# A change to a kernel

A Trainium2 kernel in raw Bass. Each change is traced through the code before it is run; then its result is given, and at the end why.

## The inputs

From the reference program:

~~~python
D_MODEL = 1024
BATCH = 1
SEQ = 256
DEPTH = 1
GRID_W = 64
CTX_LEN = 256
N_DA_HEADS = 4
DA_HEAD_DIM = 64
DA_V_DIM = 2 * DA_HEAD_DIM
QK_WIDTH = N_DA_HEADS * 2 * DA_HEAD_DIM
ATTN_WIDTH = N_DA_HEADS * DA_V_DIM
N_FOURIER_GROUPS = 4
FOURIER_GROUP_DIM = 128
FOURIER_WIDTH = N_FOURIER_GROUPS * FOURIER_GROUP_DIM
MIX_WIDTH = ATTN_WIDTH + FOURIER_WIDTH
IN_PROJ_WIDTH = 2 * QK_WIDTH + ATTN_WIDTH + FOURIER_WIDTH
ROPE_THETA = 10000.0
ROPE_AXIS_DIM = DA_HEAD_DIM // 2
Q_BLOCK = 128
N_GROUPS = 4
EXPERTS_PER_GROUP = 8
N_EXPERTS = N_GROUPS * EXPERTS_PER_GROUP
TOP_K = 2
D_EXPERT = 512
MOE_BLOCK = 128
N_MOD = 6
EPS = 1e-6
DEPTH_2 = 2
N_MIXERS = 4
D_FF = 2816
REL_BUCKETS = 32
REL_MAX_DIST = 2048
REL_HEADS = 8
A_HEADS = 8
A_HEAD_DIM = D_MODEL // A_HEADS
IDX_HEADS = 8
IDX_DIM = 64
TOPK_MAX = 256
A_SPLITS = (D_MODEL, 2 * D_MODEL, 3 * D_MODEL,
            3 * D_MODEL + IDX_HEADS * IDX_DIM,
            3 * D_MODEL + IDX_HEADS * IDX_DIM + IDX_DIM)
def setup_inputs(seed=0):
    out = dict(first_inputs(seed))
    for name, value in second_inputs(seed + 1).items():
        if name != "x":
            out[name + "_2"] = value
    return out
def setup_inputs(seed=0):
    import zlib
    import numpy as np
    out = dict(_drawn_inputs(seed))
    spreads = {}
    factors = {'g_mix_norm': 2.755,
     'lambda_q1': 3.524,
     'lambda_k1': 5.768,
     'g_subln': 3.322,
     'b_router_group': 5.204,
     'b_router_expert': 5.559,
     'b_b_in_2': 3.993,
     'b_ln_g_2': 3.439,
     'b_ln_b_2': 8.0,
     'g_ffn_norm': 3.057,
     'b_b_sp_2': 3.297}
    for name, (base, spread) in spreads.items():
        noise = np.random.default_rng([zlib.crc32(name.encode()), seed]).standard_normal(out[name].shape)
        drawn = base * np.exp(spread * noise) if base else spread * noise
        out[name] = __import__('jax').numpy.asarray(drawn.astype(out[name].dtype))
    for name, factor in factors.items():
        out[name] = (out[name] * factor).astype(out[name].dtype)
    return out
~~~

## The kernel

This version passes the check below. Parts that the changes do not touch are left out, as marked.

~~~python
import math
from contextlib import ExitStack
import numpy as np
import concourse.bass as bass
from concourse import mybir
ALU = mybir.AluOpType
ACT = mybir.ActivationFunctionType
F32 = mybir.dt.float32
F32R = mybir.dt.float32r
AX_X = mybir.AxisListType.X
P = 128
D = 1024
KT = D // P
T = 256
TT = T // P
CTX = 256
EPS = 1e-6
UW = 256
RING = 4
SPLIT = 3
FRONT = 20
# ... lines 22 to 28 stand in the diff
FF = 2816
FFC = FF // UW
# ... lines 31 to 39 left out
CONSTS = {}
_at = 0
# ... lines 42 to 48 stand in the diff
FIRST = CONSTS["ones"][1]
# ... lines 50 to 53 left out
U_MOE = U_OUT + 4
U_F = [U_MOE]
# ... lines 56 to 62 left out
C_F = [i * FFC for i in range(4)]
C_H = [0, FFC, 2 * FFC, 3 * FFC + 12]
# ... lines 65 to 77 left out
def constants():
    c = np.zeros((P, NCONST), np.float64)
    def put(name, a):
        lo, _ = CONSTS[name]
        c[:a.shape[0], lo:lo + a.shape[1]] = a
# ... lines 83 to 102 left out
        lo = CONSTS["dft_cos"][0] + t * T
        c[:, lo:lo + T] = cn[t * P:(t + 1) * P]
        lo = CONSTS["dft_sin"][0] + t * T
# ... lines 106 to 109 left out
    for t in range(TT):
        lo = CONSTS["causal"][0] + t * T
# ... lines 112 to 119 left out
        sel[32 * g, 2 * g] = sel[32 * g + 1, 2 * g + 1] = 1.0
# ... lines 121 to 127 stand in the diff
    return c.astype(np.float32)
def build(nc, x, c, ctx, c_ctx, w_ada, b_ada, g_mix_norm, g_ffn_norm, w_in, lambda_q1, lambda_k1,
# ... lines 130 to 134 left out
    with stack:
        def sb(name, shape, dt=F32):
            return stack.enter_context(nc.sbuf_tensor(name, shape, dt))
        def sem(name):
            return stack.enter_context(nc.semaphore(name))
        ring = sb("ring", [P, RING, KT * UW])
        xT = sb("xT", [P, KT, T])
        scr_at = nc.sbuf_base
        scr = sb("scr", [P, KT * T])
        hT = scr[:, :].rearrange("p (k t) -> p k t", k=KT)
        split_at = nc.sbuf_base
        w_hi, w_lo = sb("w_hi", [P, SPLIT, KT * UW], F32R), sb("w_lo", [P, SPLIT, KT * UW], F32R)
# ... lines 147 to 150 left out
        hid_hi, hid_lo = sb("hid_hi", [P, 2, 2, T], F32R), sb("hid_lo", [P, 2, 2, T], F32R)
        gated_at = nc.sbuf_base
        gated = sb("gated", [P, 6 * 512])
# ... lines 154 to 157 left out
        arena = sb("arena", [P, 18432])
        ex_ring = nc.alloc_sbuf_tensor_at("ex_ring", [P, 2 * SPLIT, EX_UNIT], F32, offset=split_at)
        h2 = nc.alloc_sbuf_tensor_at("h2", [P, TT, KT, P], F32, offset=h_at)
        acc = stack.enter_context(nc.psum_tensor("acc", [P, KT, T], F32))
        wk = stack.enter_context(nc.psum_tensor("wk", [P, 4, 512], F32))
        accf = acc[:, :, :].rearrange("p k t -> p (k t)")
# ... lines 164 to 167 left out
        ident, ones, rot, flip = const("ident"), const("ones"), const("rot"), const("flip")
# ... lines 169 to 175 left out
        before, slots = const("before"), const("slots")
        blocks, within = const("blocks"), const("within")
        used = [0]
        def area(n, at=None):
            if at is None:
                at = used[0]
                used[0] += n
            assert at + n <= 18432, (at, n)
            return arena[:, at:at + n]
# ... lines 185 to 193 left out
        g_fin2 = cols[:, 120:128]
# ... lines 195 to 211 left out
        eps_col = sm(1)
# ... lines 213 to 222 left out
        unit_done = sem("unit_done")
        consts_in, rows_in, x_in, ctx_in = sem("consts_in"), sem("rows_in"), sem("x_in"), sem("ctx_in")
        side_in = sem("side_in")
# ... lines 226 to 231 stand in the diff
        reldist_sb, reldist_out = sem("reldist_sb"), sem("reldist_out")
# ... lines 233 to 237 left out
        sq_ready, ss_ready, std_ready = sem("sq_ready"), sem("ss_ready"), sem("std_ready")
        h_scaled, h_shifted = sem("h_scaled"), sem("h_shifted")
        sum_ready, gate_scaled, y_done = sem("sum_ready"), sem("gate_scaled"), sem("y_done")
        u_ready, ffg_ready, rstd_ready = sem("u_ready"), sem("ffg_ready"), sem("rstd_ready")
# ... lines 242 to 255 left out
        resid_ready, bank_whole = sem("resid_ready"), sem("bank_whole")
# ... lines 257 to 260 left out
        h2_ps, h2_ready, rank_ps, rank_ready = sem("h2_ps"), sem("h2_ready"), sem("rank_ps"), sem("rank_ready")
# ... lines 262 to 270 stand in the diff
# ... lines 271 to 280 left out
# ... lines 281 to 287 stand in the diff
# ... lines 288 to 321 left out
        a_own, s_own = arena[:, 7048:7056], arena[:, 7056:7064]
# ... lines 323 to 337 stand in the diff
        slot_gate = sb("slot_gate", [P, 2])
# ... lines 339 to 349 left out
        def ex_slot(s, j, p):
            lo = s % 2 * EX_UNIT
            return ex_home(3 * p + s // 2, j)[:, lo:lo + EX_UNIT]
        rank = gated[:, 2816:2880].rearrange("p (t e) -> p t e", t=TT)
        r_rank = gated[:, 2816:2880].rearrange("p (t e) -> p e t", t=TT)
# ... lines 355 to 366 left out
        bias = area(3072).rearrange("p (h j) -> p h j", h=8)
# ... lines 368 to 390 left out
        parts = const("parts")
        stB = sm(64)
# ... lines 393 to 404 left out
# ... lines 405 to 410 stand in the diff
# ... lines 411 to 446 left out
        def wide_of(view, lo, half):
# ... lines 448 to 454 stand in the diff
        mix_lo = nc.alloc_sbuf_tensor_at("mix_lo", [P, KT, T], F32R, offset=hid_at)
        gate_low, up_low = (gated[:, 2048 + 512 * q:2560 + 512 * q].rearrange("p (m t) -> p m t", m=2) for q in range(2))
        def halves(hi, v, w=UW, rows=False):
            a = hi[:, v % SPLIT, :]
            return a.rearrange("p (k f) -> p k f", k=2) if rows else a[:, 0:KT * w].rearrange("p (k f) -> p k f", k=KT)
# ... lines 460 to 486 left out
        TURN_PAIRS = 4
# ... lines 488 to 498 left out
        def _(sp):
# ... lines 500 to 517 left out
            def swiglu(u0, n, gate, up, down):
                def step(s, s_static, i):
                    u = u0 + 2 + 3 * (s_static - 1)
                    if s_static > 1 or i is not None:
                        fetch(u, slot_cols(u), gate(s_static, s, i), i)
                    fetch(u + 1, slot_cols(u + 1), up(s_static, s, i), i)
                    fetch(u + 2, slot_rows(u + 2), down(s_static - 1, s, i), i)
                step(1, 1, None)
                turns, rest = swiglu_steps(n)
                with sp.Fori(0, turns) as i:
                    for j in range(LOOP):
                        step(j, 2 + j, i)
                for s in rest:
                    step(s, s, None)
                u = u0 + 3 * n - 1
                fetch(u, slot_rows(u), down(n - 1, n, None))
# ... lines 534 to 544 left out
            def half_in(g, j, p, h, landing=None):
                lo, m = h * EX_UNIT, 3 * p + g
                sp.dma_start(ex_home(m, j)[:, lo:lo + EX_UNIT],
# ... lines 548 to 562 stand in the diff
            sp.wait_ge(exp_ready, 8)
# ... lines 564 to 566 left out
            sp.wait_ge(grp_out, 20)
# ... lines 568 to 589 left out
            def dense(view, off):
                def at(ch, _, i):
                    return view[off + ch if i is None else i * LOOP + (off + ch)]
                return at
            def feed_first(n):
# ... lines 595 to 601 stand in the diff
                sp.wait_ge(spread_done, NP + 1)
                with sp.Fori(0, NE) as i:
                    for half in range(2):
                        sp.wait_ge(fb_down, i * 2 + (half + 1))
                        sp.dma_start(fb_w[:, 0, :].rearrange("p (k f) -> p k f", k=KT), gate_v[half, i]).then_inc(fb_in, 16)
# ... lines 607 to 633 left out
# ... lines 634 to 640 stand in the diff
# ... lines 641 to 664 left out
            def halves_apart(banks, v):
                wh, wl = halves(w_hi, v), halves(w_lo, v)
                for m in range(2):
                    f = slice(m * P, (m + 1) * P)
# ... lines 669 to 674 stand in the diff
            def first_halves_apart(banks, v, fresh):
                wh, wl = halves(w_hi, v), halves(w_lo, v)
                for k in range(KT):
                    pe.wait_ge(h_hi_ready, fresh + k + 1)
                    for m in range(2):
                        f = slice(m * P, (m + 1) * P)
                        mm(banks[:, m, 0:T], wh[:, k, f], h_hi[:, k, :], start=k == 0, stop=False, skip_group_check=True)
                        mm(banks[:, m, T:2 * T], wl[:, k, f], h_hi[:, k, :], start=False, stop=False,
                           skip_group_check=True)
# ... lines 684 to 739 left out
            def norm(n, bank, o=None):
                o = wk[:, bank, 0:T] if o is None else o
                sq = scr[:, :].rearrange("p (k t) -> p k t", k=KT)
                for k in range(KT):
                    if k % 2 == 0:
                        pe.wait_ge(sq_ready, 4 * n + k // 2 + 1)
                    last = mm(o, ones, sq[:, k, :], start=(k == 0), stop=(k == KT - 1))
                last.then_inc(ss_ready, 1)
# ... lines 748 to 826 left out
            for t in range(TT):
                for k in range(KT):
                    last = nc.tensor.transpose(acc[:, k, t * P:(t + 1) * P], c_rows[:, t, k * P:(k + 1) * P], ident)
# ... lines 830 to 836 stand in the diff
# ... lines 837 to 1024 left out
            mm(wk[:, 3, NE:2 * NE], ones, chosen[0], start=False, stop=True, skip_group_check=True).then_inc(rank_ps, 1)
# ... lines 1026 to 1045 stand in the diff
                    last = mm(dst[:, T:T + 2], pick_at[:, t, :], gate_pick[:, t, :],
                              start=(t == 0), stop=(t == TT - 1))
# ... lines 1048 to 1059 stand in the diff
                    return v if i is None else i * (TURN_PAIRS * n) + v
# ... lines 1061 to 1110 stand in the diff
                        turn_pick()
            pe.wait_ge(h2_ready, 2)
            gather(0, None, 0)
            gather(0, None, 1)
# ... lines 1115 to 1121 stand in the diff
                    last = nc.tensor.transpose(wk[0:NE, 2, t * P:(t + 1) * P], over[:, t, :], ident)
# ... lines 1123 to 1142 left out
            def down3(v, x, opens, ends=False):
                wh, wl = halves(w_hi, v, rows=True), halves(w_lo, v, rows=True)
                for m, k in ([(m, k) for m in range(KT) for k in range(2)] if ends else
                             [(m, k) for k in range(2) for m in range(KT)]):
                    f = slice(m * P, (m + 1) * P)
                    last = triple(acc[:, m, :], (wh[:, k, f], wl[:, k, f]), (x[0][:, k, :], x[1][:, k, :]),
                                  opens and k == 0 and m % 2 == 0, True)
# ... lines 1150 to 1156 stand in the diff
                        v = split(u + j, i)
                        if ch:
                            n = c0 + ch
                            pe.wait_ge((gate_summed, up_summed)[j], n if i is None else i * LOOP + n)
                        banks = wk[:, 2 * j:2 * j + 2, :]
                        if ch == 0 and j == 0 and i is None:
                            last = first_halves_apart(banks, v, fresh)
                        else:
                            last = halves_apart(banks, v)
# ... lines 1166 to 1177 stand in the diff
                def step(s, i):
                    u = u0 + 2 + 3 * (s - 1)
                    gate_up(u, s, i)
                    down(u + 2, s - 1, i)
                step(1, None)
                turns, rest = swiglu_steps(n)
                with pe.Fori(0, turns) as i:
                    for j in range(LOOP):
                        step(2 + j, i)
                for s in rest:
                    step(s, None)
# ... lines 1189 to 1196 stand in the diff
                v = split(U_A + a)
# ... lines 1198 to 1337 left out
            for a in range(12):
                v = split(U_BOUT + a)
                pe.wait_ge(hid_lo_ready, C_HB + a + 1)
# ... lines 1341 to 1355 stand in the diff
            def link(ins):
                chain[0] += 1
                ins.then_inc(act_step, 1)
                act.wait_ge(act_step, chain[0])
# ... lines 1360 to 1381 left out
            def norm(n, src, bank, after=None, last_split=None):
                for c in range(4):
                    square(n, src, c, after)
                root(n, wk[:, bank, 0:T])
                if last_split is not None:
                    split_high(last_split)
# ... lines 1388 to 1548 left out
            def rows_of(t):
                act.wait_ge(h2_ps, t + 1)
                A(h2[:, t, :, :], accf[:, t * D:(t + 1) * D].rearrange("p (q k) -> p k q", k=KT),
                  ACT.Copy, scale=r_col[:, t:t + 1]).then_inc(h2_ready, 1)
# ... lines 1553 to 1556 left out
# ... lines 1557 to 1582 stand in the diff
# ... lines 1583 to 1585 left out
            with act.If(overflown):
# ... lines 1587 to 1601 left out
                for q in range(4):
                    act.dma_start(gates[:, 8 * q:8 * q + 8, :],
                                  gates_dram[8 * q:8 * q + 8, :].rearrange("(o e) t -> o e t", o=1)
                                  .to_broadcast([P, 8, T])).then_inc(gates_in, 16)
                with act.Fori(0, NE) as i:
# ... lines 1607 to 1613 stand in the diff
                        return v if i is None else i * LOOP + v
                    if ch >= 2:
                        act.wait_ge(hidden_ready, at(c0 + ch - 1))
                    act.wait_ge(gate_scaled, at(c0 + ch + 1))
# ... lines 1618 to 1629 left out
                def step(ch, i):
# ... lines 1631 to 1633 left out
# ... lines 1634 to 1639 stand in the diff
# ... lines 1640 to 1768 left out
            for a in range(12):
                if a + 2 < 12:
                    pair_high(a + 2)
                if a < 11:
# ... lines 1773 to 1784 stand in the diff
                nc.gpsimd.tensor_tensor(dst, src, hi.bitcast(F32), ALU.subtract).then_inc(ready, 1)
            def hidden(ch0, n):
                def one(ch, i):
                    pool.wait_ge(hid_hi_ready, ch0 + ch + 1 if i is None else i * LOOP + (ch0 + ch + 1))
# ... lines 1789 to 1826 left out
        def _(dve):
            chain = [0]
            def link(ins):
                chain[0] += 1
                ins.then_inc(dve_step, 1)
                dve.wait_ge(dve_step, chain[0])
# ... lines 1833 to 1861 left out
            def norm(n, src, dst, gcol):
                dve.wait_ge(std_ready, n + 1)
                link(V.reciprocal(rstd[:, 0:T], std[:, 0:T]))
                for k in range(KT):
                    V.scalar_tensor_tensor(dst[:, k, :], src[:, k, :], gcol[:, k:k + 1], rstd[:, 0:T],
                                           ALU.mult, ALU.mult).then_inc(h_scaled, 1)
# ... lines 1868 to 1882 left out
            V.tensor_tensor(w_lo[:, 0, half:], ring[:, U_IN % RING, half:], w_hi[:, 0, half:].bitcast(F32),
                            ALU.subtract).then_inc(w_lo_ready, 1)
            for k in range(KT):
# ... lines 1886 to 1891 stand in the diff
            link(V.reciprocal(rstd_ctx, std_ctx))
            for k in range(KT):
                V.scalar_tensor_tensor(hcT[:, k, :], cT[:, k, :], a_mix[:, 1, k:k + 1], rstd_ctx,
                                       ALU.mult, ALU.mult).then_inc(h_scaled, 1)
# ... lines 1896 to 2047 left out
            dve.wait_ge(rt_mask, 1)
# ... lines 2049 to 2058 stand in the diff
            link(V.tensor_reduce(out=den, in_=gate_of, op=ALU.add, axis=AX_X))
# ... lines 2060 to 2063 left out
            def overflow():
# ... lines 2065 to 2067 left out
                V.tensor_scalar(flag[:, :], most, float(TAKES), None, ALU.is_gt).then_inc(rank_ready, 1)
            def choose(p, i):
# ... lines 2070 to 2108 stand in the diff
# ... lines 2109 to 2179 left out
                    def at(v):
                        return v if i is None else i * LOOP + v
# ... lines 2182 to 2241 left out
            def ffn_resid(n, c):
                m = slice(2 * c, 2 * c + 2)
                whole(n if n < 3 else 4, c, U_F[n] + 3 * FFC)
                V.scalar_tensor_tensor(xT[:, m, :], acc[:, m, :], 0.5, xT[:, m, :], ALU.mult, ALU.add).then_inc(resid_ready, 1)
# ... lines 2246 to 2404 left out
            def b_resid(c):
                m = slice(2 * c, 2 * c + 2)
                whole(3, c, U_BOUT + 12)
                V.tensor_tensor(xT[:, m, :], acc[:, m, :], xT[:, m, :], ALU.add).then_inc(resid_ready, 1)
# ... lines 2409 to 2417 stand in the diff
        "w_router_expert", "b_router_expert", "w_gate", "w_up", "w_down", "g_final", "norm_g_2", "final_g_2",
# ... lines 2419 to 2439 left out
~~~

## The check

Each version is built for the chip and then run in the instruction-level simulator with its race detector on. The run must end, and the outputs must be finite and agree with the reference within bounds. A version can fail by a data race, a semaphore race, a deadlock, NaN or inf, wrong values, a read of memory that it has not written, or a refusal by the build. The simulator fills memory that was never written with NaN and refuses most reads of bytes that still belong to an earlier tile. The race detector takes semaphore waits and drains, with what follows from them, as order. Queue order serves between TensorE's matmuls and transposes, except in the row-tile case below; on another engine it does not order a compute instruction's write after an earlier compute instruction's read, whatever the distance. It also counts as data races, when nothing orders them, two engines on one PSUM bank and 32-partition quadrant, reads included; two matmuls from different row tiles of one tiling mode into one bank and quadrant; and two Pool instructions in which different Q7 cores both read or both write the same 16 partitions, the cores being counted from each operand's start partition. A wait on an engine's compute instruction covers its earlier compute instructions. Most reads of SBUF or PSUM bytes last written under another tensor's name are refused, padding included.

## Change 1, to the kernel above

~~~diff
--- before.py
+++ after.py
@@ -22,7 +22,8 @@
 TURN = 12
 HEADS1, HD1 = 4, 64
 NE, DE = 32, 512
-SLOTS = 64
+SLOTS = 32
+PAIR = 2 * SLOTS
 NP = NE // 2
 EX_UNIT = 2048
 TAKES = SLOTS
@@ -42,7 +43,7 @@
 for _name, _w in (("ident", P), ("sel", 8), ("ones", P), ("buckets", 512), ("rot", P), ("flip", P), ("cos", T), ("sin", T),
                   ("dft_cos", TT * T), ("dft_sin", TT * T), ("dft_ccos", P), ("dft_csin", P),
                   ("causal", TT * T), ("groups", 8),
-                  ("before", P), ("slots", SLOTS), ("parts", 4), ("blocks", 16), ("within", 8)):
+                  ("before", P), ("slots", PAIR), ("parts", 4), ("blocks", 16), ("within", 8)):
     CONSTS[_name] = (_at, _at + _w)
     _at += _w
 NCONST = _at
@@ -121,7 +122,7 @@
     put("sel", sel)
     put("groups", np.tile(np.arange(8)[None, :] - 99.0, (P, 1)))
     put("before", np.triu(np.ones((P, P)), 1))
-    put("slots", np.tile(np.where(np.arange(SLOTS) < TAKES, np.arange(SLOTS) + 1, -7)[None, :], (P, 1)))
+    put("slots", np.tile(np.arange(PAIR) % SLOTS + 1, (P, 1)))
     put("blocks", (p[:, None] // 8 == np.arange(16)[None, :]).astype(np.float64))
     put("within", (p[:, None] % 8 == np.arange(8)[None, :]).astype(np.float64))
     put("parts", np.array([[0, 1, 0, 1], [1, -1, 0, 1], [0, 1, 1, -1], [1, -1, 1, -1]]))
@@ -226,6 +227,7 @@
         dve_step, act_step = sem("dve_step"), sem("act_step")
         const_set = sem("const_set")
         c_in, c_ps = sem("c_in"), sem("c_ps")
+        ctx_summed = sem("ctx_summed")
         x_scaled = sem("x_scaled")
         first_hi, first_lo = sem("first_hi"), sem("first_lo")
         vec_ps, cols_ready, csil_ready = sem("vec_ps"), sem("cols_ready"), sem("csil_ready")
@@ -262,9 +264,9 @@
         ex_in, ex_rest = [sem(f"ex_in{c}") for c in range(4)], [sem(f"ex_rest{j}") for j in range(2)]
         ex_done, pick_ready = sem("ex_done"), sem("pick_ready")
         xg_ps, xg_ready = sem("xg_ps"), sem("xg_ready")
-        ex_silu, ex_hidden, turned_ps, turned_ready = (sem("ex_silu"), sem("ex_hidden"), sem("turned_ps"),
-                                                       sem("turned_ready"))
-        y0_ps, y_hi_ready, y_ready = sem("y0_ps"), sem("y_hi_ready"), sem("y_ready")
+        ex_copied, turned_ps, ex_silu, hidT_ready = (sem("ex_copied"), sem("turned_ps"), sem("ex_silu"),
+                                                     sem("hidT_ready"))
+        y_hi_ready, y_ready = sem("y_hi_ready"), sem("y_ready")
         gate0_ready = sem("gate0_ready")
         spread_ps, spread_ready, spread_done = sem("spread_ps"), sem("spread_ready"), sem("spread_done")
         fb_in, fb_up, fb_silu, fb_mul, fb_hidden, fb_down = (sem("fb_in"), sem("fb_up"), sem("fb_silu"),
@@ -281,7 +283,8 @@
         ln_mean, ln_var, ln_std, ln_ready = sem("ln_mean"), sem("ln_var"), sem("ln_std"), sem("ln_ready")
         rows_closed = sem("rows_closed")
         sp_ps, sp_done = sem("sp_ps"), sem("sp_done")
-        fin_ps, fin_sb, out_done = sem("fin_ps"), sem("fin_sb"), sem("out_done")
+        turned_x, x_rows_ready = sem("turned_x"), sem("x_rows_ready")
+        fin_sb, out_done = sem("fin_sb"), sem("out_done")
         reldist_dram = nc.dram_tensor("reldist_dram", (HEADS2, 512), F32, kind="Internal").ap()
         gates_dram = nc.dram_tensor("gates_dram", (NE, T), F32, kind="Internal").ap()
         base1 = area(8192)
@@ -323,15 +326,15 @@
         std_col, r_col = arena[:, 7064:7066], arena[:, 7066:7068]
         sq_some = arena[:, 0:2 * T]
         used[0] = 0
-        xg = area(2 * KT * P).rearrange("p (b k s) -> p b k s", b=2, k=KT)
-        ex_sil = area(DE).rearrange("p (j f) -> p j f", j=4)
+        xg = area(2 * KT * PAIR).rearrange("p (b k s) -> p b k s", b=2, k=KT)
+        ex_sil = area(4 * PAIR).rearrange("p (j s) -> p j s", j=4)
         ex_rows = area(DE).rearrange("p (j f) -> p j f", j=4)
-        hidT = area(DE).rearrange("p (j s) -> p j s", j=4)
+        hidT = area(4 * PAIR).rearrange("p (j s) -> p j s", j=4)
         rounded_at = arena_at + 4 * used[0]
-        area(2 * D + 2 * T)
-        y_hi = nc.alloc_sbuf_tensor_at("y_hi", [P, D], F32R, offset=rounded_at)
-        y_lo = nc.alloc_sbuf_tensor_at("y_lo", [P, D], F32R, offset=rounded_at + 4 * D)
-        spread = nc.alloc_sbuf_tensor_at("spread", [P, 2, T], F32R, offset=rounded_at + 8 * D)
+        area(D + 2 * T)
+        y_hi = nc.alloc_sbuf_tensor_at("y_hi", [P, D // 2], F32R, offset=rounded_at)
+        y_lo = nc.alloc_sbuf_tensor_at("y_lo", [P, D // 2], F32R, offset=rounded_at + 2 * D)
+        spread = nc.alloc_sbuf_tensor_at("spread", [P, 2, T], F32R, offset=rounded_at + 4 * D)
         pick_at = area(TT * P).rearrange("p (t s) -> p t s", t=TT)
         gate_pick = area(2 * TT).rearrange("p (t e) -> p t e", t=TT)
         assert used[0] <= NE * T
@@ -405,6 +408,7 @@
         reltab = sb("reltab", [32, HEADS2])
         reldist = gated[0:HEADS2, 0:512]
         rstd_ctx, std_ctx = gated[:, 1024:1024 + T], gated[:, 1280:1280 + T]
+        ctx_sum = gated[:, 1792:1792 + T]
         mod_rows = gated[:, 2048:2560]
         rows2d = lambda v: v.rearrange("(r q) -> r q", q=P)
         ROWS = [(rows1[0:48, :], rows2d(b_ada[0])), (rows1[48:56, :], rows2d(g_mix_norm[0])),
@@ -448,7 +452,11 @@
             return view[:, half * (KT // 2):(half + 1) * (KT // 2), lo:lo + 2 * UW]
         def slot_rows(u):
             return ring[:, u % RING, :].rearrange("p (k f) -> p k f", k=2)
-        fin = arena[:, 0:2048]
+        fin = arena[:, 0:2048].rearrange("p (t d) -> p t d", t=TT)
+        y_rows = arena[:, 2048:4096].rearrange("p (t d) -> p t d", t=TT)
+        resid_rows = arena[:, 4096:6144].rearrange("p (t d) -> p t d", t=TT)
+        gfin_rows, row_scr = arena[:, 16384:16384 + D], arena[:, 17408:17408 + 512]
+        row_col = stB[:, 0:16]
         sq2 = arena[:, 0:2048]
         std3, rstd3 = arena[:, 2048:2048 + T], arena[:, 2560:2560 + T]
         mix_hi = nc.alloc_sbuf_tensor_at("mix_hi", [P, KT, T], F32R, offset=gated_at)
@@ -548,15 +556,15 @@
                              ex_views[g][2 * p + j, :, lo:lo + EX_UNIT]).then_inc(landing or ex_in[m % 4], 16)
             def refill(m, i):
                 (p, g), (q, f) = divmod(m, 3), divmod(m - 4, 3)
-                n = 6 * q + 2 * f + 2
-                sp.wait_ge(ex_done, n if i is None else i * (6 * TURN_PAIRS) + n)
+                n = 4 * q + (4 if f == 2 else 2)
+                sp.wait_ge(ex_done, n if i is None else i * (4 * TURN_PAIRS) + n)
                 for j in range(2):
                     e = 2 * p + j if i is None else i * (2 * TURN_PAIRS) + (2 * p + j)
                     sp.dma_start(ex_home(m, j), ex_views[g][e, :, :]).then_inc(ex_in[m % 4], 16)
             def refill_halves(m, rest=False):
                 (p, g), (q, f) = divmod(m, 3), divmod(m - 4, 3)
                 for h in range(2):
-                    sp.wait_ge(ex_done, 6 * q + 2 * f + h + 1)
+                    sp.wait_ge(ex_done, 4 * q + (2 if f == 2 else 0) + h + 1)
                     for j in range(2):
                         half_in(g, j, p, h, ex_rest[j] if rest and h else None)
             half_in(0, 0, 1, 0)
@@ -595,7 +603,7 @@
                 swiglu_first(U_F[n], dense(ffin_v[n], 0), dense(ffin_v[n], FFC))
             def feed(n):
                 swiglu(U_F[n], FFC, dense(ffin_v[n], 0), dense(ffin_v[n], FFC), dense(ffout_v[n], 0))
-            sp.wait_ge(ex_done, 6 * (NP - 1))
+            sp.wait_ge(ex_done, 4 * (NP - 1))
             feed_first(0)
             sp.wait_ge(rank_ready, 1)
             with sp.If(sp.value_load(flag[0:1, 0:1], min_val=0, max_val=1)):
@@ -634,7 +642,7 @@
             feed(3)
             for t in range(TT):
                 sp.wait_ge(fin_sb, t + 1)
-                sp.dma_start(out[0, t * P:(t + 1) * P, :], fin[:, t * D:(t + 1) * D]).then_inc(out_done, 16)
+                sp.dma_start(out[0, t * P:(t + 1) * P, :], fin[:, t, :]).then_inc(out_done, 16)
             sp.wait_ge(out_done, 16 * TT)
         @block.tensor
         def _(pe):
@@ -669,6 +677,7 @@
                     for k in range(KT):
                         mm(banks[:, m, :], wh[:, k, f], h_both[:, k, :, :], start=k == 0, stop=False,
                            skip_group_check=True)
+                    for k in range(KT):
                         last = mm(banks[:, m, T:2 * T], wl[:, k, f], h_hi[:, k, :], start=False, stop=k == KT - 1,
                                   skip_group_check=True)
                 return last
@@ -830,7 +839,8 @@
             last.then_inc(ctx_ps, 1)
             v = split(U_IN + 1)
             group(lambda b: project3(b, v), ends_unit=True)
-            norm(1, 0, accf[:, 0:T])
+            pe.wait_ge(ctx_summed, 1)
+            mm(accf[:, 0:T], ones, ctx_sum, start=True, stop=True).then_inc(ss_ready, 1)
             pe.wait_ge(lamp_ready, 1)
             mm(accf[:, 1024:1026], ones[0:64, :], lam_prod[0:64, :], start=True, stop=True).then_inc(lam_ps, 1)
             for a in range(2, 4):
@@ -1026,20 +1036,15 @@
             mm(wk[:, 0, 0:NE], ones, chosen[0], start=True, stop=False)
             mm(wk[:, 0, 0:NE], ones, chosen[1], start=False, stop=True).then_inc(rank_ps, 1)
             def gather(p, i, half):
-                b = 1
-                if half and p == 0:
-                    b = 2
-                elif half:
-                    n = 2 * p + 1
-                    pe.wait_ge(xg_ready, n if i is None else i * (2 * TURN_PAIRS) + n)
-                else:
+                if not half:
                     pe.wait_ge(pick_ready, p + 1 if i is None else i * TURN_PAIRS + (p + 1))
                 for q in range(4):
+                    k = 4 * half + q
                     for t in range(TT):
-                        last = mm(wk[:, b, q * P:(q + 1) * P], h2[:, t, 4 * half + q, :], pick_at[:, t, :],
+                        last = mm(wk[:, 1, k * PAIR:(k + 1) * PAIR], h2[:, t, k, :], pick_at[:, t, 0:PAIR],
                                   start=(t == 0), stop=(t == TT - 1))
                 last.then_inc(xg_ps, 1)
-            def turn_pick(dst=wk[:, 0, :]):
+            def turn_pick(dst=wk[:, 3, :]):
                 for t in range(TT):
                     nc.tensor.transpose(dst[:, t * P:(t + 1) * P], pick_at[:, t, :], ident)
                 for t in range(TT):
@@ -1048,12 +1053,12 @@
                 last.then_inc(spread_ps, 1)
             def scatter(p):
                 for m in range(KT):
+                    half = slice(m // 4 * PAIR, (m // 4 + 1) * PAIR)
                     for y in (y_hi, y_lo):
-                        last = mm(acc[:, m, :], y[:, m * P:(m + 1) * P], spread[:, p % 2, :],
+                        last = mm(acc[:, m, :], y[half, m % 4 * P:(m % 4 + 1) * P], spread[half, p % 2, :],
                                   start=(p == 0 and m % 2 == 0 and y is y_hi), stop=True, skip_group_check=True)
                     if p == NP - 1 and m == 3:
                         last.then_inc(spread_done, 1)
-                        pe.wait_ge(y_ready, 2 * NP)
                 last.then_inc(spread_done, 1)
             def expert_pair(p, i):
                 def at(v, n=1):
@@ -1061,50 +1066,51 @@
                 def both_in(g):
                     m = 3 * p + g
                     pe.wait_ge(ex_in[m % 4], at(ex_count(m), 24))
+                def strip(n, j):
+                    lo = n * PAIR + j * SLOTS
+                    return slice(lo, lo + SLOTS)
                 pe.wait_ge(xg_ready, at(2 * p + 1, 2))
                 if p:
                     pe.wait_ge(spread_ready, at(p + 1))
-                for s in range(4):
-                    if s % 2 == 0:
-                        both_in(s // 2)
-                    if s == 1:
+                both_in(0)
+                both_in(1)
+                for s in range(2):
+                    if s:
                         pe.wait_ge(xg_ready, at(2 * p + 2, 2))
                     for q in range(4):
-                        k = 4 * (s % 2) + q
-                        for j in range(2):
-                            own = slice(j * SLOTS, (j + 1) * SLOTS)
-                            last = mm(wk[own, s // 2, :], xg[:, p % 2, k, own], ex_slot(s, j, p)[:, q * DE:(q + 1) * DE],
-                                      start=(k == 0), stop=(k == KT - 1), skip_group_check=True)
+                        k = 4 * s + q
+                        for g in range(2):
+                            for j in range(2):
+                                last = mm(wk[strip(g, j), 0, :], xg[:, p % 2, k, j * SLOTS:(j + 1) * SLOTS],
+                                          ex_slot(2 * g + s, j, p)[:, q * DE:(q + 1) * DE],
+                                          start=(k == 0), stop=(k == KT - 1), skip_group_check=True)
                     last.then_inc(ex_done, 1)
-                    if p == 0 and s == 1:
+                    if p == 0 and s == 0:
                         pe.wait_ge(gate0_ready, 1)
                         turn_pick(accf[:, 0:512])
                 if p:
-                    pe.wait_ge(y_ready, at(2 * p, 2))
+                    pe.wait_ge(y_ready, at(p))
                     scatter(p - 1)
-                pe.wait_ge(ex_hidden, at(p + 1))
+                pe.wait_ge(ex_copied, at(p + 1))
                 for j in range(4):
-                    last = nc.tensor.transpose(wk[:, 0, j * P:(j + 1) * P], ex_rows[:, j, :], ident)
+                    last = nc.tensor.transpose(wk[:, 3, j * P:(j + 1) * P], ex_rows[:, j, :], ident)
                 last.then_inc(turned_ps, 1)
                 if p < NP - 1:
                     gather(p + 1, i, 0)
-                pe.wait_ge(turned_ready, at(p + 1))
+                pe.wait_ge(hidT_ready, at(p + 1))
                 for s in range(2):
                     if s == 0:
                         both_in(2)
                     elif p == NP - 1:
                         for j in range(2):
                             pe.wait_ge(ex_rest[j], 16)
-                    for half in range(2):
-                        for f in range(2):
+                    for f in range(2):
+                        for half in range(2):
                             for j in range(2):
-                                own = slice(j * SLOTS, (j + 1) * SLOTS)
                                 c = f * D + half * 512
-                                last = mm(wk[own, 2 + half, :], hidT[:, 2 * s + f, own],
+                                last = mm(wk[strip(half, j), 2, :], hidT[:, 2 * s + f, j * SLOTS:(j + 1) * SLOTS],
                                           ex_slot(4 + s, j, p)[:, c:c + 512], start=(s == 0 and f == 0),
                                           stop=(s == 1 and f == 1), skip_group_check=True)
-                        if s and not half:
-                            last.then_inc(y0_ps, 1)
                     last.then_inc(ex_done, 1)
                     if s == 0 and p < NP - 1:
                         gather(p + 1, i, 1)
@@ -1115,7 +1121,7 @@
             pe.wait_ge(rank_ready, 1)
             overflown = pe.value_load(flag[0:1, 0:1], min_val=0, max_val=1)
             expert_pairs(pe, expert_pair)
-            pe.wait_ge(y_ready, 2 * NP - 1)
+            pe.wait_ge(y_ready, NP)
             scatter(NP - 1)
             with pe.If(overflown):
                 for t in range(TT):
@@ -1150,7 +1156,30 @@
                     if ends and k and m in (1, 3, 5):
                         last.then_inc(bank_whole, 1)
                 return last
-            def swiglu(u0, c0, ch0, n, j_norm, before_last=None):
+            def down_rows3(v, b, opens, ends=False):
+                wh, wl = halves(w_hi, v, rows=True), halves(w_lo, v, rows=True)
+                for t in range(TT):
+                    r = slice(t * P, (t + 1) * P)
+                    for half in range(2):
+                        c = slice(half * 512, (half + 1) * 512)
+                        o = accf[:, t * D + half * 512:t * D + (half + 1) * 512]
+                        for k in range(2):
+                            mm(o, hid_hi[:, b, k, r], wh[:, k, c], start=opens and k == 0, stop=False, skip_group_check=True)
+                            mm(o, hid_hi[:, b, k, r], wl[:, k, c], start=False, stop=False, skip_group_check=True)
+                        for k in range(2):
+                            last = mm(o, hid_lo[:, b, k, r], wh[:, k, c], start=False, stop=True, skip_group_check=True)
+                        if ends and (t, half) != (1, 1):
+                            last.then_inc(bank_whole, 1)
+                return last
+            def turn_resid():
+                pe.wait_ge(resid_ready, 28)
+                pe.wait_ge(std_ready, 9)
+                for t in range(TT):
+                    for k in range(KT):
+                        last = nc.tensor.transpose(accf[:, t * D + k * P:t * D + (k + 1) * P],
+                                                   xT[:, k, t * P:(t + 1) * P], ident)
+                    last.then_inc(turned_x, 1)
+            def swiglu(u0, c0, ch0, n, j_norm, before_last=None, as_rows=False):
                 fresh = KT * (j_norm + 1)
                 def gate_up(u, ch, i):
                     for j in range(2):
@@ -1166,12 +1195,19 @@
                         last.then_inc(unit_done, 1)
                         if ch == 0 and j == 1:
                             totals(j_norm, accf[:, 0:512])
+                        if as_rows and ch == 1 and j == 0 and i is None:
+                            turn_resid()
                 def down(u, ch, i):
                     v = split(u, i)
                     if ch == 0 and i is None:
                         pe.wait_ge(std_ready, j_norm + 4)
                     n = ch0 + ch + 1
                     pe.wait_ge(hid_lo_ready, n if i is None else i * LOOP + n)
+                    if as_rows:
+                        if ch == 0 and i is None:
+                            pe.wait_ge(x_rows_ready, TT)
+                        down_rows3(v, ch % 2, ch == 0, i is None and ch == FFC - 1).then_inc(unit_done, 1)
+                        return
                     down3(v, (hid_hi[:, ch % 2, :, :], hid_lo[:, ch % 2, :, :]), ch == 0,
                           i is None and ch == FFC - 1).then_inc(unit_done, 1)
                 gate_up(u0, 0, None)
@@ -1189,8 +1225,8 @@
                 if before_last is not None:
                     before_last()
                 down(u0 + 3 * n - 1, n - 1, None)
-            def feed(n, j_norm, before_last=None):
-                swiglu(U_F[n], C_F[n], C_H[n], FFC, j_norm, before_last)
+            def feed(n, j_norm, before_last=None, as_rows=False):
+                swiglu(U_F[n], C_F[n], C_H[n], FFC, j_norm, before_last, as_rows)
             feed(0, 0)
             g0 = 20
             def aunit(a):
@@ -1341,15 +1377,7 @@
                 down3(v, (hid_hi[:, a % 2, :, :], hid_lo[:, a % 2, :, :]), a == 0, a == 11).then_inc(unit_done, 1)
                 if a + 4 < 12:
                     spatial(a + 4)
-            feed(3, 5)
-            norm(9, 0)
-            for t in range(TT):
-                for k in range(KT):
-                    if t == 0:
-                        pe.wait_ge(h_scaled, 2 * KT + k + 1)
-                    last = nc.tensor.transpose(accf[:, t * D + k * P:t * D + (k + 1) * P],
-                                               hT[:, k, t * P:(t + 1) * P], ident)
-                last.then_inc(fin_ps, 1)
+            feed(3, 5, as_rows=True)
         @block.scalar
         def _(act):
             chain = [0]
@@ -1557,26 +1585,27 @@
             def gathered(p, i, half):
                 n = 2 * p + half + 1
                 act.wait_ge(xg_ps, n if i is None else i * (2 * TURN_PAIRS) + n)
-                b = 2 if half and p == 0 else 1
                 for q in range(4):
                     n = 4 * half + q
-                    last = A(xg[:, p % 2, n, :], wk[:, b, q * P:(q + 1) * P], ACT.Identity, bias=s_own[:, n:n + 1],
+                    last = A(xg[:, p % 2, n, :], wk[:, 1, n * PAIR:(n + 1) * PAIR], ACT.Identity, bias=s_own[:, n:n + 1],
                              scale=a_own[:, n:n + 1])
                 last.then_inc(xg_ready, 1)
             def expert_pair(p, i):
                 def at(v, n=1):
                     return v if i is None else i * (TURN_PAIRS * n) + v
-                act.wait_ge(ex_done, at(6 * p + 2, 6))
-                A(ex_sil, wk[:, 0, :].rearrange("s (q j) -> s j q", j=4), ACT.Silu).then_inc(ex_silu, 1)
+                act.wait_ge(spread_ready, at(p + 1))
+                act.wait_ge(ex_done, at(4 * p + 2, 4))
+                A(ex_rows, wk[:, 0, :].rearrange("s (q j) -> s j q", j=4), ACT.Copy,
+                  scale=slot_gate[:, p % 2:p % 2 + 1]).then_inc(ex_copied, 1)
+                act.wait_ge(turned_ps, at(p + 1))
+                A(ex_sil, wk[:, 3, :].rearrange("p (j c) -> p j c", j=4)[:, :, 0:PAIR], ACT.Silu).then_inc(ex_silu, 1)
                 if p < NP - 1:
                     gathered(p + 1, i, 0)
                     gathered(p + 1, i, 1)
                 else:
                     split_high(12)
-                act.wait_ge(y0_ps, at(p + 1))
-                A(y_hi[:, 0:512], wk[:, 2, :], ACT.Copy).then_inc(y_hi_ready, 1)
-                act.wait_ge(ex_done, at(6 * p + 6, 6))
-                A(y_hi[:, 512:1024], wk[:, 3, :], ACT.Copy).then_inc(y_hi_ready, 1)
+                act.wait_ge(ex_done, at(4 * p + 4, 4))
+                A(y_hi[:, :], wk[:, 2, :], ACT.Copy).then_inc(y_hi_ready, 1)
             gathered(0, None, 0)
             gathered(0, None, 1)
             act.wait_ge(rank_ready, 1)
@@ -1607,7 +1636,7 @@
                     for hf in range(2):
                         act.wait_ge(fb_up, i * 2 + (hf + 1))
                         A(fb_sil.rearrange("p m t -> p (m t)"), wk[:, 0, :], ACT.Silu).then_inc(fb_silu, 1)
-            def swiglu(u0, c0, n, j_norm):
+            def swiglu(u0, c0, n, j_norm, as_rows=False):
                 v0 = split_of(u0)
                 def silu(ch, i):
                     def at(v):
@@ -1634,6 +1663,10 @@
                     if ch == 0:
                         fold_root(j_norm, accf[:, 0:512])
                     silu(ch, i)
+                    if as_rows and ch == 1 and i is None:
+                        for t in range(TT):
+                            act.wait_ge(turned_x, t + 1)
+                            A(resid_rows[:, t, :], accf[:, t * D:(t + 1) * D], ACT.Copy).then_inc(x_rows_ready, 1)
                     low_half(ch, i, 1)
                     split_high(v + 1 + SPLIT, i)
                     high(ch, i)
@@ -1773,12 +1806,19 @@
                     split_high(VB + 24 + a)
             fold(5, norm2[:, 40:48])
             split_high(VB + 24 + 11)
-            swiglu(U_F[3], C_F[3], FFC, 5)
-            norm(9, xT, 0, (resid_ready, 28, 1))
-            act.wait_ge(fin_ps, 1)
-            A(fin[:, 0:D], accf[:, 0:D], ACT.Copy).then_inc(fin_sb, 1)
-            act.wait_ge(fin_ps, 2)
-            A(fin[:, D:2 * D], accf[:, D:2 * D], ACT.Copy).then_inc(fin_sb, 1)
+            act.dma_start(gfin_rows, final_g_2.rearrange("(o d) -> o d", o=1).to_broadcast([P, D])).then_inc(consts_in, 16)
+            swiglu(U_F[3], C_F[3], FFC, 5, as_rows=True)
+            A(row_col[:, 15:16], eps_col, ACT.Sqrt)
+            for t in range(TT):
+                for half in range(2):
+                    b = 2 * t + half
+                    act.wait_ge(resid_ready, 28 + b + 1)
+                    if b:
+                        act.wait_ge(sq_ready, 36 + b)
+                    A(row_scr, y_rows[:, t, half * 512:(half + 1) * 512], ACT.Square,
+                      accum_out=row_col[:, b:b + 1]).then_inc(sq_ready, 1)
+                act.wait_ge(sum_ready, 6 + t + 1)
+                A(row_col[:, 6 + t:7 + t], row_col[:, 4 + t:5 + t], ACT.Sqrt, bias=eps_col, scale=1.0 / D).then_inc(std_ready, 1)
         @block.gpsimd
         def _(pool):
             def low(dst, src, hi, ready):
@@ -1886,6 +1926,10 @@
                 shifted_low(k)
             split_low(1)
             split_low(2)
+            dve.wait_ge(sq_ready, 8)
+            link(V.tensor_tensor(scr[:, 0:4 * T], scr[:, 0:4 * T], scr[:, 4 * T:8 * T], ALU.add))
+            link(V.tensor_tensor(scr[:, 0:2 * T], scr[:, 0:2 * T], scr[:, 2 * T:4 * T], ALU.add))
+            V.tensor_tensor(ctx_sum, scr[:, 0:T], scr[:, T:2 * T], ALU.add).then_inc(ctx_summed, 1)
             split_low(3)
             dve.wait_ge(std_ready, 2)
             dve.wait_ge(h_lo_ready, KT)
@@ -2049,10 +2093,13 @@
             dve.wait_ge(rank_ps, 1)
             link(V.scalar_tensor_tensor(rank, wk[:, 3, 0:2 * NE].rearrange("p (t e) -> p t e", t=TT), 1.0, mask,
                                         ALU.add, ALU.mult))
-            V.tensor_tensor(pick_at.rearrange("p t (j s) -> p t j s", j=2),
-                            slots.rearrange("p (t j s) -> p t j s", t=1, j=1).to_broadcast([P, TT, 2, SLOTS]),
-                            rank[:, :, 0:2].rearrange("p t (j s) -> p t j s", s=1).to_broadcast([P, TT, 2, SLOTS]),
-                            ALU.is_equal).then_inc(pick_ready, 1)
+            for d in range(2):
+                last = V.tensor_tensor(pick_at[:, :, d * PAIR:(d + 1) * PAIR].rearrange("p t (j s) -> p t j s", j=2),
+                                       slots[:, 0:SLOTS].rearrange("p (t j s) -> p t j s", t=1, j=1)
+                                       .to_broadcast([P, TT, 2, SLOTS]),
+                                       rank[:, :, 0:2].rearrange("p t (j s) -> p t j s", s=1)
+                                       .to_broadcast([P, TT, 2, SLOTS]), ALU.is_equal)
+            last.then_inc(pick_ready, 1)
             dve.wait_ge(rt_exp, 2)
             V.tensor_reduce(out=gsum, in_=raised[:, :, 32:36], op=ALU.add, axis=AX_X)
             link(V.tensor_tensor(gate_of, raised[:, :, 0:32], mask, ALU.mult))
@@ -2070,39 +2117,34 @@
                 for j in range(2):
                     e = 2 * p + j if i is None else i * (2 * TURN_PAIRS) + (2 * p + j)
                     for t in range(TT):
-                        V.tensor_scalar(pick_at[:, t, j * SLOTS:(j + 1) * SLOTS], slots, r_rank[:, e, t:t + 1],
+                        V.tensor_scalar(pick_at[:, t, :].rearrange("p (d j s) -> p j d s", d=2, j=2)[:, j, :, :],
+                                        slots.rearrange("p (d s) -> p d s", d=2), r_rank[:, e, t:t + 1],
                                         None, ALU.is_equal)
                     last = V.tensor_copy(gate_pick[:, :, j], r_gate[:, e, :])
                 last.then_inc(pick_ready, 1)
-            def turned_pick(p, i, src=wk[:, 0, :]):
+            def turned_pick(p, i, src=wk[:, 3, :]):
                 dve.wait_ge(spread_ps, p + 1 if i is None else i * TURN_PAIRS + (p + 1))
                 V.tensor_copy(spread[:, p % 2, :], src[:, 0:T])
                 for j in range(2):
-                    own = slice(j * SLOTS, (j + 1) * SLOTS)
+                    own = slice(PAIR + j * SLOTS, PAIR + (j + 1) * SLOTS)
                     last = V.tensor_copy(slot_gate[own, p % 2:p % 2 + 1], src[own, T + j:T + j + 1])
                 last.then_inc(spread_ready, 1)
             def expert_pair(p, i):
                 def at(v, n=1):
                     return v if i is None else i * (TURN_PAIRS * n) + v
                 dve.wait_ge(ex_silu, at(p + 1))
-                dve.wait_ge(spread_ready, at(p + 1))
-                dve.wait_ge(ex_done, at(6 * p + 4, 6))
-                V.scalar_tensor_tensor(ex_rows, wk[:, 1, :].rearrange("s (q j) -> s j q", j=4),
-                                       slot_gate[:, p % 2:p % 2 + 1], ex_sil, ALU.mult, ALU.mult).then_inc(ex_hidden, 1)
-                dve.wait_ge(turned_ps, at(p + 1))
-                V.tensor_copy(hidT.rearrange("p j s -> p (j s)"), wk[:, 0, :]).then_inc(turned_ready, 1)
+                V.tensor_tensor(hidT, wk[:, 3, :].rearrange("p (j c) -> p j c", j=4)[:, :, PAIR:2 * PAIR], ex_sil,
+                                ALU.mult).then_inc(hidT_ready, 1)
                 if p < NP - 1:
                     turned_pick(p + 1, i)
                 if p < NP - 2:
                     choose(p + 2, i)
                 if p == NP - 1:
                     split_low(12)
-                for half in range(2):
-                    part = slice(512 * half, 512 * half + 512)
-                    dve.wait_ge(y_hi_ready, at(2 * p + half + 1, 2))
-                    V.tensor_tensor(y_lo[:, part], wk[:, 2 + half, :], y_hi[:, part].bitcast(F32),
-                                    ALU.subtract).then_inc(y_ready, 1)
+                dve.wait_ge(y_hi_ready, at(p + 1))
+                V.tensor_tensor(y_lo[:, :], wk[:, 2, :], y_hi[:, :].bitcast(F32), ALU.subtract).then_inc(y_ready, 1)
             overflow()
+            V.memset(slot_gate[0:PAIR, :], 1.0)
             dve.wait_ge(rank_ready, 1)
             turned_pick(0, None, accf[:, 0:512])
             dve.wait_ge(xg_ps, 2)
@@ -2409,9 +2451,25 @@
             fold(5, norm2[:, 40:48], b_resid, VB + 24 + 10)
             split_low(VB + 24 + 11)
             swiglu(U_F[3], C_F[3], C_H[3], FFC, 5)
-            for c in range(4):
-                ffn_resid(3, c)
-            norm(9, xT, hT, g_fin2)
+            dve.wait_ge(consts_in, 32)
+            dve.wait_ge(x_rows_ready, TT)
+            for t in range(TT):
+                for half in range(2):
+                    b, c = 2 * t + half, slice(half * 512, (half + 1) * 512)
+                    if b < 3:
+                        dve.wait_ge(bank_whole, 12 + b + 1)
+                    else:
+                        dve.wait_ge(unit_done, U_F[3] + 3 * FFC)
+                    V.scalar_tensor_tensor(y_rows[:, t, c], accf[:, t * D + half * 512:t * D + (half + 1) * 512], 0.5,
+                                           resid_rows[:, t, c], ALU.mult, ALU.add).then_inc(resid_ready, 1)
+                dve.wait_ge(sq_ready, 36 + 2 * t + 2)
+                V.tensor_tensor(row_col[:, 4 + t:5 + t], row_col[:, 2 * t:2 * t + 1], row_col[:, 2 * t + 1:2 * t + 2],
+                                ALU.add).then_inc(sum_ready, 1)
+                dve.wait_ge(std_ready, 9 + t + 1)
+                V.reciprocal(row_col[:, 8 + t:9 + t], row_col[:, 6 + t:7 + t]).then_inc(rstd_ready, 1)
+                dve.wait_ge(rstd_ready, 6 + t + 1)
+                V.scalar_tensor_tensor(fin[:, t, :], y_rows[:, t, :], row_col[:, 8 + t:9 + t], gfin_rows,
+                                       ALU.mult, ALU.mult).then_inc(fin_sb, 1)
     return nc
 _INS = ["x", "c", "ctx", "c_ctx", "w_ada", "b_ada", "g_mix_norm", "g_ffn_norm", "w_in", "lambda_q1", "lambda_k1",
         "lambda_q2", "lambda_k2", "g_subln", "w_fourier", "w_out", "w_router_group", "b_router_group",
~~~

### Trace

1. The hunks, in order.
- SLOTS falls from 64 to 32, PAIR = 64, and the "slots" constant stays 64 wide, now holding 1..32 twice.
- `ctx_summed` is added. The pair semaphores become `ex_copied, turned_ps, ex_silu, hidT_ready`; `y0_ps` goes. `turned_x` and `x_rows_ready` are new.
- xg, ex_sil, hidT, y_hi, y_lo and spread are resized in the arena. ctx_sum takes gated 1792:2048. The final row buffers take arena 0:6144 and 16384:17920.
- The sync engine's `ex_done` thresholds go from 6 per pair to 4.
- TensorE: halves_apart is reordered and norm 1 becomes a single matmul. gather writes only wk bank 1, turn_pick uses bank 3, gate/up use strips of bank 0, and down uses strips of bank 2. scatter uses 64 rows. The last feed gives rows.
- ScalarE: gathered, expert_pair, final copies, squares and roots.
- VectorE: context sum, doubled picks, hidT product, y_lo, memset of slot_gate, final rows.

2. Gate/up strips. `strip(g, j)` gives partitions 64g + 32j, so the four accumulations start at 0, 32, 64 and 96 in wk bank 0. Each has M = 32 and K = 128. Do the interleaved start flags clear one another? The PSUM page of the Trainium skill has first_mm clear one bank on only the quadrants written, so four groups in four quadrants are independent. Each runs k = 0..7 with start at k = 0.

3. `ex_done` count. Gate/up add 2 and down adds 2, so 4 per pair. ScalarE waits 4p+2 and 4p+4. refill with f = 0 or 1 waits 4q+2, both gate/up weight sets being read together, and with f = 2 waits 4q+4. For the halves, f = 2 waits 4q+3 and 4q+4, matching down's s = 0 and 1. f = 0 or 1 wait 4q+1 and 4q+2, matching the k halves. feed_first waits 4(NP-1) = 60. The counts agree.

4. gather, the bank. Eight k regions of 64 columns fill 512 fp32, exactly one bank. Half 0 writes columns 0:256 and half 1 writes 256:512. Each region finishes t = 0 then t = 1 before the next start, so cleared bits lose no sum.

5. gather, the order against its reader. The old half 1 had `pe.wait_ge(xg_ready, n)` with n = 2p+1, or went to bank 2 at p = 0. The new code is `if not half: pe.wait_ge(pick_ready, ...)`, and half 1 waits on nothing. Does another line hold half 1 away from ScalarE's read of half 0?
First trip on TensorE: `pe.wait_ge(h2_ready, 2)`, `gather(0, None, 0)` (its last matmul makes xg_ps 1), `gather(0, None, 1)` at once.
ScalarE runs `gathered(0, None, 0)`: `act.wait_ge(xg_ps, n)` with n = 1, then four activations reading `wk[:, 1, n * PAIR:(n + 1) * PAIR]` for n = 0..3. TensorE may meanwhile write columns 256:512 of the same bank on all 128 partitions. xg_ps = 1 does not cover half 1, and TensorE waits for no ScalarE event. The columns are disjoint but bank and quadrants are shared. The PSUM page says such a pair raises a collision whatever the columns, and the check counts it as a data race.

6. Could an unseen line repair this? The call sites of gather are printed one after the other, and the body of gathered shows its wait of 1. Left-out lines 1553 to 1556 on ScalarE come before the def of gathered. Only a wait for xg_ps 2 there would cover it, which would make the printed wait idle. VectorE's `dve.wait_ge(xg_ps, 2)` orders VectorE, not ScalarE.

7. Middle trip, p = 5. TensorE issues gather(6, i, 0), making xg_ps 13. It waits for hidT_ready 6, runs the eight s = 0 down matmuls, then gather(6, i, 1). hidT_ready follows ex_silu, which ScalarE raises before `gathered(p + 1, i, 0)`. So ScalarE's bank 1 reads of half 0 are again unordered with the half 1 writes. The last gather, for pair 15 in p = 14, has the same shape.

8. Bank 3. The row transposes write it; ScalarE reads columns 0:64 of each block, then VectorE reads 64:128 after ex_silu. turn_pick comes after PE's hidT_ready wait. The next transposes follow `pe.wait_ge(spread_ready, at(p + 1))`. Ordered.

9. Banks 0 and 2. Pair p+1's gate/up starts after ex_copied p+1, passed inside pair p. The bank 2 reuse at pair p follows y_ready p. At p = 0 rank_ready precedes the pairs, so the counts in bank 0 have been read. VectorE's product has one PSUM input, which is legal.

10. slot_gate. VectorE sets partitions 0:64 to 1.0 and copies gates to 64:128. The gate half stays unscaled and the up half is scaled. The transposed blocks have gate at columns 0:64 and up at 64:128, which matches silu(gate) times up. pick_at is doubled, so spread holds both partition halves for scatter. Do scatter's two 64-row tiles share a bank? m = 0..3 use banks 0 and 1, m = 4..7 use banks 2 and 3, so they never meet.

11. Context sum. VectorE waits for sq_ready 8, folds eight squares to two with linked adds, then writes ctx_sum; TensorE waits for ctx_summed before the ones matmul. Closed by that wait.

12. Final rows. turn_resid transposes into acc banks 0,1 then 2,3. ScalarE copies each t after turned_x, and down waits x_rows_ready 2 before writing. The squares wait on sq_ready before reusing row_scr. bank_whole gains three. Whether consts_in stands at 16 before the new load rests on lines left out.

13. The riskiest finding is step 5. It occurs on the first gather and again in each later pair, with no closing line, where the old code had a wait or another bank. It is an ordering fault, so values may look right while the race detector should report. Everything before it in the program closes as far as printed. The forecast is a data race through a PSUM bank conflict on wk bank 1.

Verdict before the run: it fails with a data race (chance of passing: 6 in 100).

### Result

The version failed with a data race.

~~~text
PsumBankConflict: PSUM bank conflict (core 0): Activation READ(wk) and the earlier PE WRITE(wk) both use PSUM bank 5, partitions 0-31, and nothing orders them: the earlier instruction is PE instruction #1066 and engine Activation is only synchronized with PE instructions through #1058.
Prior Instruction I-2358 :  PE Matmult out=[dt.float32@wk_set+960:[[2048, 128], [1, 64]]] in=[dt.float32@arena_set+3712:[[18432, 128], [1, 64]], dt.float32@h2_50_set+1920:[[2048, 128], [1, 128]]] start_tensor_calc=False stop_tensor_calc=True tile_size=(128, 128) tile_position=(0, 0)  update:S[xg_ps]++1
Current Instruction I-9635 : ACT Activation wait:S[xg_ps]>=1 out=[dt.float32@arena_set:[[18432, 128], [1, 64]]] in=[dt.float32@wk_set+512:[[2048, 128], [1, 64]], dt.float32@arena_set+7056:[[18432, 128], [1, 1]], dt.float32@arena_set+7048:[[18432, 128], [1, 1]], 0] func=ActivationFunctionType.Identity 
~~~

## Trying a fix

Step 5 found this: PE #1066, the matmul raising xg_ps to 2, writes wk bank 1 (PSUM bank 5) at column 960, while ScalarE, synchronized only through #1058, reads columns 512:576. TensorE's half 1 must wait for half 0's xg_ready; this wait covers step 7's pairs too.

~~~diff
--- before.py
+++ after.py
@@ -1039,4 +1039,7 @@
                 if not half:
                     pe.wait_ge(pick_ready, p + 1 if i is None else i * TURN_PAIRS + (p + 1))
+                else:
+                    n = 2 * p + 1
+                    pe.wait_ge(xg_ready, n if i is None else i * (2 * TURN_PAIRS) + n)
                 for q in range(4):
                     k = 4 * half + q
~~~

ScalarE raises xg_ready to 2p+1 after its four half 0 reads, which need only half 0's xg_ps. Half 1 then starts after them, and no cycle arises, since ex_silu comes before those reads. The loop term matches two increments per pair. The remaining risk is a second fault that this one hid, most likely in the new final rows: the sum_ready, rstd_ready and consts_in counts and the arena areas rest on lines left out. Chance of passing: 77 in 100.

The patched version passed the check.

The run confirms that the new wait removes the conflict and brings no deadlock in the simulator; the patched version was not run on a chip. It cures the fault and gives up only the overlap of TensorE's half 1 with ScalarE's half 0 reads; both halves stay in one bank. Another place to mend is `gathered`, where half 0 could wait for xg_ps 2p+2.

## Why change 1 failed

The rule is in the check's description and on the PSUM page of the Trainium skill: two engines on one bank and 32-partition quadrant need an order, even at disjoint columns. Before the change, bank 2 kept the halves of pair 0 apart, and in later pairs TensorE waited for xg_ready 2p+1.

On a chip, harm comes when the accesses overlap: the page reports `PSUM_COLLISION`, status 1004, and mostly wrong data for colliding readers.

The trace in hindsight. The forecast was right, and by the true cause. Step 5 decided it. Step 1 is wrong in a detail that does not bear on the result: `spread` keeps its shape `[P, 2, T]` and only moves in the arena. Step 6 is overstated in one phrase: "Only a wait for xg_ps 2 there would cover it". A ScalarE wait on a signal that another engine, itself not held behind ScalarE's half 0 reads, raises after its own wait for xg_ps 2 would cover it as well. Step 6 touched left-out lines; the message settles that doubt, since it shows ScalarE not yet ordered after half 1. Step 12 left `consts_in` open to lines not printed; the patched version keeps that code, so its simulator run met no fault there. The later-pair race of step 7 follows from the code but was not reported.

To carry over. When a change packs two PSUM results into one bank and drops a wait or an alternate bank, check that the reader of the first result is ordered against the writes of the second; disjoint columns do not separate two engines in a shared bank and quadrant.
